# A change to a kernel

A Trainium2 kernel in Tile. Each change is traced through the code before it is run; then its result is given, and at the end why.

## The inputs

From the reference program:

~~~python
D_MODEL = 1024
BATCH = 1
SEQ = 1024
DEPTH = 2
HEAD_DIM = 64
M_HEADS = 4
M_DIM = 64
CONV_WIDTH = 4
CHUNK = 128
S_HEADS = 8
S_KV_HEADS = 2
WINDOW = 128
D_HEADS = 4
D_QK = 32
D_V = 64
Q_BLOCK = 128
ROPE_THETA = 10000.0
D_FF = 4 * D_MODEL
EPS = 1e-6
M_WIDTH = M_HEADS * M_DIM
S_WIDTH = S_HEADS * HEAD_DIM
S_KV_WIDTH = S_KV_HEADS * HEAD_DIM
D_QK_WIDTH = D_HEADS * 2 * D_QK
D_WIDTH = D_HEADS * D_V
MIX_WIDTH = M_WIDTH + S_WIDTH + D_WIDTH
SPLIT_SIZES = (M_WIDTH, M_WIDTH, M_WIDTH, M_WIDTH, M_HEADS, M_HEADS,
               S_WIDTH, S_KV_WIDTH, S_KV_WIDTH,
               D_QK_WIDTH, D_QK_WIDTH, D_WIDTH)
IN_WIDTH = sum(SPLIT_SIZES)
kernel_name = 'hybrid_mlstm_swa_diffattn_block'
_drawn_inputs = setup_inputs
def setup_inputs(seed: int = 0) -> dict:
    key = jax.random.key(seed)
    ks = jax.random.split(key, 21)
    f32 = jnp.float32
    def nrm(k, shape, scale):
        return jax.random.normal(k, shape, f32) * scale
    def gain(k, shape):
        return 1.0 + 0.02 * jax.random.normal(k, shape, f32)
    return {
        'x': jax.random.normal(ks[0], (BATCH, SEQ, D_MODEL), f32),
        'w_in': nrm(ks[1], (DEPTH, D_MODEL, IN_WIDTH), D_MODEL ** -0.5),
        'conv_w': nrm(ks[2], (DEPTH, CONV_WIDTH, 2 * M_WIDTH), CONV_WIDTH ** -0.5),
        'conv_b': nrm(ks[3], (DEPTH, 2 * M_WIDTH), 0.01),
        'i_bias': nrm(ks[4], (DEPTH, M_HEADS), 0.1),
        'f_bias': 3.0 + nrm(ks[5], (DEPTH, M_HEADS), 0.5),
        'm_norm_g': gain(ks[6], (DEPTH, M_WIDTH)),
        'sinks': nrm(ks[7], (DEPTH, S_HEADS), 0.5),
        'lam_q1': nrm(ks[8], (DEPTH, D_QK), 0.1),
        'lam_k1': nrm(ks[9], (DEPTH, D_QK), 0.1),
        'lam_q2': nrm(ks[10], (DEPTH, D_QK), 0.1),
        'lam_k2': nrm(ks[11], (DEPTH, D_QK), 0.1),
        'sub_g': gain(ks[12], (DEPTH, D_V)),
        'w_out': nrm(ks[13], (DEPTH, MIX_WIDTH, D_MODEL), MIX_WIDTH ** -0.5),
        'w_up': nrm(ks[14], (DEPTH, D_MODEL, D_FF), D_MODEL ** -0.5),
        'w_down': nrm(ks[15], (DEPTH, D_FF, D_MODEL), D_FF ** -0.5),
        'g_pre_mix': gain(ks[16], (DEPTH, D_MODEL)),
        'g_post_mix': gain(ks[17], (DEPTH, D_MODEL)),
        'g_pre_mlp': gain(ks[18], (DEPTH, D_MODEL)),
        'g_post_mlp': gain(ks[19], (DEPTH, D_MODEL)),
    }
def setup_inputs(seed=0):
    import zlib
    import numpy as np
    out = dict(_drawn_inputs(seed))
    spreads = {}
    factors = {'conv_b': 8.0,
     'i_bias': 64.0,
     'm_norm_g': 15.801,
     'sinks': 34.022,
     'sub_g': 13.056,
     'g_post_mix': 2.798,
     'g_pre_mlp': 3.265,
     'g_post_mlp': 3.481}
    for name, (base, spread) in spreads.items():
        noise = np.random.default_rng([zlib.crc32(name.encode()), seed]).standard_normal(out[name].shape)
        drawn = base * np.exp(spread * noise) if base else spread * noise
        out[name] = __import__('jax').numpy.asarray(drawn.astype(out[name].dtype))
    for name, factor in factors.items():
        out[name] = (out[name] * factor).astype(out[name].dtype)
    return out
~~~

## The kernel

This version passes the check below. Parts that the changes do not touch are left out, as marked.

~~~python
import math
from contextlib import ExitStack, nullcontext
import numpy as np
import concourse.bass as bass
import concourse.tile as tile
from concourse import mybir
from concourse._compat import with_exitstack
F32 = mybir.dt.float32
F32R = mybir.dt.float32r
BF16 = mybir.dt.bfloat16
AF = mybir.ActivationFunctionType
ALU = mybir.AluOpType
AX = mybir.AxisListType
P = 128
T = 1024
DM = 1024
DFF = 4096
DEPTH = 2
EPS = 1e-6
NEG = -1e30
POS = 1e30
NT = T // P
EARLY = 100000
PB_IB, PB_FB, PB_SINK, PB_MG, PB_SUBG, PB_LAM = 0, 4, 8, 16, 272, 336
PB_W = 464
@with_exitstack
def hybrid_kernel(ctx: ExitStack, tc: tile.TileContext, x_in, w_t, w_g, w_v, w_out, w_up, w_down,
                  pb, cv, gains, g_mlp, rope_t, masks, out):
    nc = tc.nc
    PSUM = bass.MemoryType.PSUM
    tc.cur_priority = 100000
    cst = ctx.enter_context(tc.tile_pool(name="cst", bufs=1))
    sm = ctx.enter_context(tc.tile_pool(name="sm", bufs=1))
    st = ctx.enter_context(tc.tile_pool(name="st", bufs=3))
    st8 = ctx.enter_context(tc.tile_pool(name="st8", bufs=5))
    pools = {}
    def pool(tag, bufs, space=None):
        kw = {} if space is None else {"space": space}
        pools[tag] = ctx.enter_context(tc.tile_pool(name="p_" + tag, bufs=bufs, **kw))
    pool("big", 6)
    pool("whl", 2)
    pool("wd", 4)
    pool("ws", 4)
    pool("e", 4)
    pool("at", 2)
    pool("pt", 2)
    pool("ev", 6)
    pool("raw", 2)
    pool("od", 3)
    pool("mo", 1)
    pool("do", 1)
    pool("mm", 2, PSUM)
    pool("ad", 2, PSUM)
    pool("as", 2, PSUM)
    pool("pvd", 1, PSUM)
    pool("pvs", 1, PSUM)
    dr = ctx.enter_context(tc.tile_pool(name="dr", bufs=2, space=bass.MemoryType.DRAM))
    nc.scalar.preload_act_table_set("natural_log_exp_and_others")
    def new(tag, shape, name, dt=F32):
        return pools[tag].tile(list(shape), dt, name=name, tag=tag)
    def BIG(name, dt=F32R):
        return new("big", (P, 4096), name, dt)
    def BIG3(name, dt=F32R):
        return BIG(name, dt).rearrange("p (t c) -> p t c", t=4)
    def EV(name, dt=F32, shape=(P, 512)):
        return new("ev", shape, name, dt)
    def PS(tag, name):
        return new(tag, (P, 512), name)
    def ahead(n):
        return tc.high_priority(offset=n) if n else nullcontext()
    def split(hi, lo, src):
        nc.scalar.copy(hi, src)
        nc.vector.tensor_sub(lo, src, hi.bitcast(F32))
    def load_w(hi, lo, src, step, gain=None):
        for c in range(0, hi.shape[1], step):
            with ahead(1000):
                r = new("raw", (P, step), "rw")
                nc.sync.dma_start(r, src[:, c:c + step])
            with ahead(1000):
                if gain is None:
                    split(hi[:, c:c + step], lo[:, c:c + step], r)
                    continue
                for j in range(step // P):
                    cs, rj, g = slice(c + j * P, c + j * P + P), r[:, j * P:j * P + P], gain[:, c // P + j:c // P + j + 1]
                    nc.scalar.activation(hi[:, cs], rj, AF.Copy, scale=g)
                    nc.vector.scalar_tensor_tensor(out=lo[:, cs], in0=rj, scalar=g, in1=hi[:, cs].bitcast(F32),
                                                   op0=ALU.mult, op1=ALU.subtract)
    x_tiles = {}
    def load_x(t):
        with ahead(5000):
            x_tiles[t] = new("e", (P, DM), "xt")
            nc.sync.dma_start(x_tiles[t], x_in[t * P:(t + 1) * P, :])
    load_x(0)
    mk = cst.tile([P, 5 * P], F32, name="mk")
# ... lines 95 to 100 left out
    jj = mk[:, 3 * P:4 * P]
    m_st = mk[:, 4 * P:5 * P]
    mdif = cst.tile([P, 512], F32, name="mdif")
    nc.vector.memset(mdif[:, 0:384], 0.0)
    nc.sync.dma_start(mdif[:, 384:512], masks[:, 6 * P:7 * P])
    m_swa = cst.tile([P, 2 * P], F32, name="m_swa")
    nc.sync.dma_start(m_swa, masks[:, 5 * P:7 * P])
    m_cur = m_swa[:, P:2 * P]
    mhalf = cst.tile([P, 8], F32, name="mhalf")
    nc.vector.memset(mhalf, -0.5)
    def rstd_of(ss, n, width):
        ms = st.tile([P, n], F32, name="ms", tag="ms")
        nc.vector.tensor_scalar(ms, ss, 1.0 / width, EPS, ALU.mult, ALU.add)
        rs = st.tile([P, n], F32, name="rs", tag="rs")
        nc.gpsimd.tensor_tensor(out=rs, in0=ms, in1=mhalf[:, 0:n], op=ALU.pow)
        return rs
    def rstd_row(src):
        junk = EV("junk", BF16, (P, 1024))
        ss = st.tile([P, 1], F32, name="ss", tag="ss")
        nc.scalar.activation(junk, src, AF.Square, accum_out=ss)
        return rstd_of(ss, 1, DM)
    def pre_norm_transpose(src, g, h, hT, lT, t):
        rs = rstd_row(src)
        if g is None:
            nc.scalar.activation(h, src, AF.Copy, scale=rs)
        else:
            scale_gain(h, src, rs, g)
        for b in range(2):
            tr = PS("as", "tr")
            for j in range(4):
                k = b * 4 + j
                nc.tensor.transpose(tr[:, j * P:(j + 1) * P], h[:, k * P:(k + 1) * P], ident)
            split(hT[:, t, b * 512:(b + 1) * 512], lT[:, t, b * 512:(b + 1) * 512], tr)
    def load_gain(dst, l, j):
        nc.scalar.dma_start(dst, gains[l, j:j + 1, :].partition_broadcast(P))
    def load_gain_halves(l, j):
        gs = []
        for hf in range(2):
            g = EV("gh")
            nc.scalar.dma_start(g, gains[l, j:j + 1, hf * 512:(hf + 1) * 512].partition_broadcast(P))
            gs.append(g)
        return gs
    def scale_gain(out, src, rs, g):
        if not isinstance(g, list):
            nc.vector.scalar_tensor_tensor(out=out, in0=src, scalar=rs, in1=g, op0=ALU.mult, op1=ALU.mult)
            return
        for hf in range(2):
            hs = slice(hf * 512, (hf + 1) * 512)
            nc.vector.scalar_tensor_tensor(out=out[:, hs], in0=src[:, hs], scalar=rs, in1=g[hf], op0=ALU.mult, op1=ALU.mult)
    hT = [BIG3(f"hT{i}") for i in range(2)]
    lT = [BIG3(f"lT{i}") for i in range(2)]
# ... lines 152 to 162 left out
    def first_norm(t):
        if t not in x_tiles:
            load_x(t)
        pre_norm_transpose(x_tiles[t], g0, x_tiles[t], hT[t // 4], lT[t // 4], t % 4)
    first_norm(0)
    x_cur = x_in
    for l in range(DEPTH):
        lam_init = 0.8 - 0.6 * math.exp(-0.3 * l)
        last_layer = l == DEPTH - 1
        pbt = sm.tile([P, PB_W], F32, name="pbt")
        nc.scalar.dma_start(pbt, pb[l:l + 1, :].partition_broadcast(P))
        cvt = sm.tile([P, 4, 5], F32, name="cvt")
        nc.scalar.dma_start(cvt, cv[l])
        lamp = EV("lamp", F32, (P, 2, 32))
        nc.vector.tensor_mul(lamp, pbt[:, PB_LAM:PB_LAM + 64].rearrange("p (a b) -> p a b", a=2),
                             pbt[:, PB_LAM + 64:PB_LAM + 128].rearrange("p (a b) -> p a b", a=2))
        lams = sm.tile([P, 2], F32, name="lams")
        nc.vector.tensor_reduce(out=lams, in_=lamp, axis=AX.X, op=ALU.add)
        lame = sm.tile([P, 2], F32, name="lame")
        nc.scalar.activation(lame, lams, AF.Exp)
        nlam = sm.tile([P, 1], F32, name="nlam")
        nc.vector.tensor_sub(nlam, lame[:, 1:2], lame[:, 0:1])
        nc.vector.tensor_scalar(nlam, nlam, -lam_init, None, ALU.add)
        nsk = sm.tile([P, 8], F32, name="nsk")
        nc.vector.tensor_scalar(nsk, pbt[:, PB_SINK:PB_SINK + 8], -1.0, None, ALU.mult)
        subg = pbt[:, PB_SUBG:PB_SUBG + 64]
        nc.vector.tensor_scalar(subg, subg, 1.0 - lam_init, None, ALU.mult)
        d_rope = [dr.tile([8, 16, 2, 2, T], F32, name=f"d_rope{i}") for i in range(2)]
        s_ropeq = dr.tile([8, 32, 2, 2, T], F32, name="s_ropeq")
        s_ropek = dr.tile([2, 32, 2, 2, T], F32, name="s_ropek")
        m_qk = dr.tile([NT, P, 4, P], F32, name="m_qk")
        m_v = dr.tile([T, 390], F32, name="m_v")
        m_g = dr.tile([T, 256], F32, name="m_g")
        m_rows = dr.tile([NT, 2, 4, P], F32, name="m_rows")
        x_mid = dr.tile([T, DM], F32, name="x_mid")
        x_new = dr.tile([T, DM], F32, name="x_new") if not last_layer else out
        def proj_tiles(*groups):
            wts = []
            for idx, _, _, _, wtag in groups:
                for i in idx:
                    if wtag == "whl":
                        w = new("whl", (P, 2, 1024), "wt", F32R)
                        hi, lo = w[:, 0], w[:, 1]
                    else:
                        hi, lo = (new(wt_, (P, 1024), "wt", F32R) for wt_ in wtag)
                    load_w(hi, lo, w_t[l, i], 512)
                    wts.append((hi, lo))
            for half in range(2):
                wi = iter(wts)
                for idx, evac, tables, rtag, _ in groups:
                    if tables is not None:
                        with ahead(1000):
                            tab = new(rtag[1], (P, 2, 512), "tab")
                            nc.sync.dma_start(tab, rope_t[tables, :, :, half * 512:(half + 1) * 512])
                    qs = []
                    for i in idx:
                        hi, lo = next(wi)
                        q = PS("mm", "pt")
                        n = 0
                        for k in range(8):
                            kc = slice(k * P, (k + 1) * P)
                            for a, b in ((hi[:, kc], hT[half][:, :, kc]), (hi[:, kc], lT[half][:, :, kc]),
                                         (lo[:, kc], hT[half][:, :, kc])):
                                nc.tensor.matmul(q, lhsT=a, rhs=b, start=n == 0, stop=n == 23)
                                n += 1
                        qs.append(q)
                        if tables is None:
                            with ahead(1000):
                                evac(i, half, q)
                    if tables is not None:
                        with ahead(1000):
                            evac(half, qs, tab, rtag[0])
        def hi_lo(r, store):
            hi = r[:, 0].bitcast(F32R)
            nc.scalar.copy(hi, r[:, 1])
            store(0)
            nc.vector.tensor_sub(r[:, 1], r[:, 1], r[:, 0])
            store(1)
# ... lines 241 to 269 left out
                def store(s_):
                    for x_ in range(2):
                        nc.sync.dma_start(d[:, :, x_, s_, hs].rearrange("h p n -> (h p) n"), r[x_ * 64:(x_ + 1) * 64, s_])
# ... lines 273 to 275 left out
        gi = sm.tile([P, 4, NT], F32, name="gi")
        gf = sm.tile([P, 4, NT], F32, name="gf")
# ... lines 278 to 281 left out
        def nat_mm(q, t, w_of, n):
            i = 0
            for k in range(8):
                lh = hT[t // 4][:, t % 4, k * P:(k + 1) * P]
                ll = lT[t // 4][:, t % 4, k * P:(k + 1) * P]
                wh, wl = w_of(k)
                for a, b in ((lh, wh), (lh, wl), (ll, wh)):
                    nc.tensor.matmul(q[:, 0:n], lhsT=a, rhs=b, start=i == 0, stop=i == 23)
                    i += 1
        def g2(t):
            q = PS("mm", "pg")
            nat_mm(q, t, lambda k: (wg[k][:, 0], wg[k][:, 1]), 392)
            with ahead(EARLY):
                nc.vector.tensor_add(gi[:, :, t], q[:, 0:4], pbt[:, PB_IB:PB_IB + 4])
                nc.vector.tensor_add(gf[:, :, t], q[:, 4:8], pbt[:, PB_FB:PB_FB + 4])
                qs_ = q[:, 8:136].rearrange("p (h c) -> p h c", h=2)
                vs = v6s[:, t].rearrange("p (h c) -> p h c", h=2)
                split(vs[:, :, 0:64], vs[:, :, 64:128], qs_)
                qd_ = q[:, 136:392].rearrange("p (h c) -> p h c", h=4)
                split(v6d[:, t, :, 0:64], v6d[:, t, :, 64:128], qd_)
        def sc32(name):
            return sm.tile([P, 32], F32, name=name)
        def v3(a):
            return a.rearrange("p (h c) -> p h c", h=4)
        em, ws, dec, u_g = sc32("em"), sc32("ws"), sc32("dec"), sc32("u_g")
        def gating():
# ... lines 308 to 311 left out
            def tmp(n=1):
                o = next(free)
                for _ in range(n - 1):
                    next(free)
                return gt_[:, o:o + 32 * n]
# ... lines 317 to 342 left out
            for h in range(4):
                nc.vector.tensor_tensor_scan(out=mpv[:, h, 1:], data0=rep[:, 1, h], data1=rep[:, 0, h], initial=0.0,
                                             op0=ALU.max, op1=ALU.add)
            mprev = mpv[:, :, 0:NT]
            mbig = tmp()
# ... lines 348 to 350 left out
            nmx = tmp()
            nc.vector.tensor_scalar(nmx, mx_g, -1.0, None, ALU.mult)
            amp = tmp()
            nc.vector.tensor_add(v3(amp), mprev, v3(nmx))
            nc.vector.tensor_add(em, bcum[:, 0], mx_g)
            nc.vector.tensor_scalar(em, em, -87.0, None, ALU.max)
            nc.scalar.activation(em, em, AF.Exp, scale=-1.0)
            nc.vector.tensor_sub(ws, u_g, mbig)
            nc.scalar.activation(ws, ws, AF.Exp)
            nc.vector.tensor_sub(v3(dec), mprev, v3(mbig))
            nc.scalar.activation(dec, dec, AF.Exp)
            prw = PS("as", "prw")
            nc.tensor.transpose(prw[0:32, 0:P], nmx, ident)
            nc.tensor.transpose(prw[0:32, P:2 * P], amp, ident)
            rows = EV("rows", F32, (32, 2, P))
            nc.vector.tensor_copy(rows.rearrange("p a c -> p (a c)"), prw[0:32, 0:2 * P])
            for a in range(2):
                for h in range(4):
                    nc.sync.dma_start(m_rows[:, a, h if a == 0 else (h % 2) * 2 + h // 2, :], rows[h * NT:(h + 1) * NT, a])
        dst = {}
        d_out = new("do", (P, 2, T), "do")
        def diff_load(h, hf):
            ks = []
            if hf == 0:
                k_ = new("wd", (P, 2, 512), "ks", F32R)
                src = d_rope[1][2 * h:2 * h + 2, :, :, :, 0:512]
                nc.sync.dma_start(k_[0:32].bitcast(F32), src[:, :, :, 0].rearrange("m p x n -> (p x) m n"))
                nc.sync.dma_start(k_[32:96].bitcast(F32), src.rearrange("m p x s n -> (p x s) m n"))
                ks = [k_[:, m] for m in range(2)]
            else:
                for m in range(2):
                    k_ = new("wd", (P, T), "ks", F32R)
                    src = d_rope[1][2 * h + m]
                    nc.sync.dma_start(k_[0:32].bitcast(F32), src[:, :, 0].rearrange("p x n -> (p x) n"))
                    nc.sync.dma_start(k_[32:96].bitcast(F32), src.rearrange("p x s n -> (p x s) n"))
                    ks.append(k_)
            q_ = new("wd", (P, 2, 512), "qs", F32R)
            src = d_rope[0][2 * h:2 * h + 2, :, :, :, hf * 512:(hf + 1) * 512]
            nc.sync.dma_start(q_[0:32].bitcast(F32), src[:, :, :, 1].rearrange("m p x n -> (p x) m n"))
            nc.sync.dma_start(q_[32:96].bitcast(F32), src.rearrange("m p x s n -> (p x s) m n"))
            return ks, q_
        drd = {}
        def dtag(k, h, g):
            return "as" if h * 4 + g < 11 and k >= 2 else "ad"
        def diff1(h, g, opnd, i):
            ks, qs = opnd
            es = dst.setdefault((h, g), [])
            if i == 0:
                drd[h, g] = st8.tile([P, 2, 2], F32, name="rd", tag="rd")
            rd = drd[h, g][:, i]
            q = 2 * g + i
            L = (q + 1) * P
            nch = (L + 511) // 512
            den = st.tile([P, 2], F32, name="den", tag="den")
            emap = []
            for m in range(2):
                e = new("e", (P, T), "e")
                nb = st.tile([P, 2], F32, name="nb", tag="nb")
# ... lines 409 to 423 left out
            r1 = st.tile([P, 1], F32, name="r1", tag="r1")
# ... lines 425 to 429 left out
        def diff2(h, g):
            es = dst[h, g]
            pv = PS("pvd", "pv")
            for kp in range(g + 1):
                tr = PS(dtag(2, h, g), "trd")
                for j in range(2):
                    kb = 2 * kp + j
                    for i in range(2):
# ... lines 438 to 440 left out
                        else:
                            nc.vector.memset(o, 0.0)
                at = new("at", (P, 2, 512), "at", F32R)
                split(at[:, 0], at[:, 1], tr)
                for j in range(2):
                    kb = 2 * kp + j
                    for s in range(2):
                        nc.tensor.matmul(pv[:, 0:256], lhsT=v6d[:, kb, h], rhs=at[:, s, j * 256:(j + 1) * 256],
                                         start=kb == 0 and s == 0, stop=kb == 2 * g + 1 and s == 1)
            ot = new("od", (P, 256), "ot")
            nc.scalar.copy(ot, pv[:, 0:256])
            dst[h, g] = ot
        def diff3(h, g):
            ot = dst[h, g]
            nat = PS(dtag(3, h, g), "nat")
            for i in range(2):
                nc.tensor.matmul(nat[:, i * P:(i + 1) * P], lhsT=ot[:, i * P:(i + 1) * P], rhs=jj, start=True, stop=True)
            ss = st.tile([P, 2], F32, name="ss2", tag="ss2")
            on = new("od", (P, 256), "on")
            for i in range(2):
                nc.scalar.activation(on[:, 128 + i * 64:192 + i * 64], nat[:, i * P:i * P + 64], AF.Square,
                                     scale=drd[h, g][:, i, 0:1], accum_out=ss[:, i:i + 1])
            rs = rstd_of(ss, 2, 64)
            nc.gpsimd.tensor_mul(rs, rs, drd[h, g][:, :, 0])
            for i in range(2):
                nc.vector.scalar_tensor_tensor(out=on[:, i * 64:(i + 1) * 64], in0=nat[:, i * P:i * P + 64],
                                               scalar=rs[:, i:i + 1], in1=subg, op0=ALU.mult, op1=ALU.mult)
            dst[h, g] = on
        def diff4(h, g):
            on = dst[h, g]
            tb = PS(dtag(4, h, g), "tb")
            for i in range(2):
                nc.tensor.transpose(tb[0:64, i * P:(i + 1) * P], on[:, i * 64:(i + 1) * 64], ident)
            nc.scalar.copy(d_out[(h % 2) * 64:(h % 2) * 64 + 64, h // 2, g * 256:(g + 1) * 256], tb[0:64, 0:256])
        mxs = {}
        def mx_tile(grp, t):
            if (grp, t) not in mxs:
                mxs[grp, t] = new("e", (P, 2, 4, P), "mxl", F32R)
            return mxs[grp, t]
        sst = {}
        sop = {}
        ptn = [0]
        def swa_load(kv, hf):
# ... lines 484 to 499 left out
        def swa1(kv, i):
            if i % 4 == 0:
                swa_load(kv, i // 4)
            kk, qq = sop["k"], sop["q"]
            nsink = nsk[:, kv * 4:kv * 4 + 4]
            k0 = max(i - 1, 0) * P
            n = P if i == 0 else 2 * P
            mask = m_cur if i == 0 else m_swa
            e = new("pt", (P, 4, 256), "es")
            sst[kv, i] = e
            nb = st.tile([P, 4], F32, name="nb4", tag="nb4")
            es_ = st.tile([P, 4], F32, name="es4", tag="es4")
            den = st.tile([P, 4], F32, name="den4", tag="den4")
            for pr in range(2):
                sp = PS("as", "ss")
                pp = slice(pr * 2, pr * 2 + 2)
                for m in range(2):
                    o = sp[:, m * 256:(m + 1) * 256]
                    for s in range(2):
                        nc.tensor.matmul(o, lhsT=qq[pr][:, m, (i % 4) * P:(i % 4 + 1) * P],
                                         rhs=kk[s][:, k0:k0 + 256], start=s == 0, stop=s == 1)
                for m in range(2):
                    hh = pr * 2 + m
                    c0 = m * 256
                    nc.vector.tensor_tensor_reduce(out=e[:, hh, 0:n], in0=sp[:, c0:c0 + n], in1=mask, scale=1.0,
                                                   scalar=3e38, op0=ALU.add, op1=ALU.min, accum_out=nb[:, hh:hh + 1])
                nc.vector.tensor_tensor(out=nb[:, pp], in0=nb[:, pp], in1=nsink[:, pp], op=ALU.min)
                for hh in range(pp.start, pp.stop):
                    nc.scalar.activation(e[:, hh, 0:n], e[:, hh, 0:n], AF.Exp, bias=nb[:, hh:hh + 1],
                                         scale=-1.0, accum_out=den[:, hh:hh + 1])
            nc.vector.tensor_sub(es_, nb, nsink)
            nc.scalar.activation(es_, es_, AF.Exp)
            nc.vector.tensor_add(den, den, es_)
            nc.vector.reciprocal(den, den)
            for hh in range(4):
                if hh == 0:
                    nc.scalar.activation(e[:, hh, 0:n], e[:, hh, 0:n], AF.Copy, scale=den[:, hh:hh + 1])
                else:
                    nc.vector.tensor_scalar(e[:, hh, 0:n], e[:, hh, 0:n], den[:, hh:hh + 1], None, ALU.mult)
        def swa2(kv, i):
            e = sst[kv, i]
            pv = PS("pvs", "pvs")
            nb_ = 1 if i == 0 else 2
            for j in range(nb_):
                kb = i if i == 0 else i - 1 + j
                tr = PS("as", "trs")
                for hh in range(4):
                    nc.tensor.transpose(tr[:, hh * P:(hh + 1) * P], e[:, hh, j * P:(j + 1) * P], ident)
                pt = sb_pt[ptn[0] % 2]
                ptn[0] += 1
                split(pt[:, 0], pt[:, 1], tr)
                for s in range(2):
                    nc.tensor.matmul(pv, lhsT=v6s[:, kb, kv * P:(kv + 1) * P], rhs=pt[:, s],
                                     start=j == 0 and s == 0, stop=j == nb_ - 1 and s == 1)
            y = EV("ys", F32, (64, 512))
            nc.scalar.copy(y, pv[64:128])
            y4 = y.rearrange("p (a b c) -> p a b c", a=2, b=2)
            p4 = pv.rearrange("p (a b c) -> p a b c", a=2, b=2)
            yy = EV("yy", F32, (P, 2, P))
            for b in range(2):
                nc.vector.tensor_add(yy[b * 64:(b + 1) * 64], y4[:, :, b, :], p4[0:64, :, b, :])
            mx = mx_tile(kv, i)
            k0 = 2 if kv == 0 else 0
            split(mx[:, 0, k0:k0 + 2], mx[:, 1, k0:k0 + 2], yy)
        zprev = {}
        def sigmoid(s, y):
            nc.vector.tensor_scalar(s, y, -44.0, None, ALU.max)
            nc.scalar.activation(s, s, AF.Exp, scale=-1.0)
            nc.scalar.activation(s, s, AF.Ln, bias=1.0)
            nc.scalar.activation(s, s, AF.Exp, scale=-1.0)
        def conv_evac(i, half, q):
            j = i - 9
            z = EV("z", F32, (P, 515))
            if half == 0:
                nc.gpsimd.memset(z[:, 0:3], 0.0)
            else:
                nc.scalar.copy(z[:, 0:3], zprev[j])
            nc.scalar.copy(z[:, 3:515], q)
            y = EV("yc")
            nc.scalar.activation(y, q, AF.Identity, scale=cvt[:, j, 3:4], bias=cvt[:, j, 4:5])
            if half == 0:
                zp = sm.tile([P, 3], F32, name=f"zp{j}")
                nc.scalar.copy(zp, z[:, 512:515])
                zprev[j] = zp
            for w in range(3):
# ... lines 585 to 594 left out
        def nat_group(idx, evac):
            wv = []
            for j in range(2):
                w = new("whl", (P, 2, 1024), "wv", F32R)
                load_w(w[:, 0], w[:, 1], w_v[l, idx, :, 1024 * j:1024 * j + 1024], 512)
                wv.append(w.rearrange("p s (k c) -> p s k c", k=4))
            for t in range(NT):
                q = PS("mm", "pn")
                nat_mm(q, t, lambda k: (wv[k // 4][:, 0, k % 4], wv[k // 4][:, 1, k % 4]), 256)
                with ahead(1000):
                    evac(t, q[:, 0:256])
        def mv_evac(t, q):
            y = EV("mv")[:, 0:390]
            y4 = y.rearrange("p (a b n) -> p a b n", a=2, b=3)
            nc.gpsimd.memset(y4[:, :, 1], 0.0)
            nc.gpsimd.memset(y4[:, :, 0:3:2, 64:65], 1.0)
            nc.scalar.copy(y4[:, :, 0:3:2, 0:64], q.rearrange("p (a b n) -> p a b n", a=2, b=2))
            nc.sync.dma_start(m_v[t * P:(t + 1) * P, :], y)
        def mo_evac(t, q):
            y = EV("mo")[:, 0:256]
            sigmoid(y, q)
            nc.vector.tensor_mul(y, y, pbt[:, PB_MG:PB_MG + 256])
            nc.sync.dma_start(m_g[t * P:(t + 1) * P, :], y)
        mst = {}
        def mlstm_init():
            b0 = BIG("mb0", F32)
            b1 = BIG("mb1", F32)
            mst["qk"] = [b0[:, j * 512:(j + 1) * 512].rearrange("p (j n) -> p j n", j=4) for j in range(2)]
            mst["qbd"] = [b0[:, 1024 + j * 512:1536 + j * 512].rearrange("p (a b n) -> p a b n", a=2, b=2) for j in range(2)]
            mst["rb"] = [b0[:, 2048 + j * 512:2560 + j * 512].rearrange("p (h n) -> p h n", h=4) for j in range(2)]
            mst["v1"] = [b0[:, 3072 + j * 390:3462 + j * 390].rearrange("p (a b n) -> p a b n", a=2, b=3) for j in range(2)]
            mst["ai"] = [b1[:, j * 256:(j + 1) * 256].rearrange("p (a n) -> p a n", a=2) for j in range(2)]
            mst["wk"] = [b1[:, 512 + j * 256:768 + j * 256].rearrange("p (h n) -> p h n", h=4) for j in range(2)]
            mst["sg"] = [b1[:, 1024 + j * 256:1280 + j * 256] for j in range(2)]
            mst["hm"] = [b1[:, 1536 + j * 512:2048 + j * 512].rearrange("p (s h n) -> p s h n", s=2, h=4) for j in range(2)]
            mst["out"] = new("mo", (P, 2, T), "mo")
            mst["stt"] = b1[:, 3072:3332].rearrange("p (a b n) -> p a b n", a=2, b=2)
            nc.gpsimd.memset(mst["stt"], 0.0)
            for j in range(2):
                for b in range(2):
                    nc.gpsimd.memset(mst["qbd"][j][(1 - b) * 64:(2 - b) * 64, :, b, :], 0.0)
        def mlstm1(c):
            cc = slice(c * P, (c + 1) * P)
            qk, qbd, rb, v1, ai, sg = (mst[n][c % 2] for n in ("qk", "qbd", "rb", "v1", "ai", "sg"))
            nc.sync.dma_start(qk, m_qk[c])
            for b in range(2):
                nc.gpsimd.tensor_copy(qbd[b * 64:(b + 1) * 64, :, b, :], qk[b * 64:(b + 1) * 64, 0:2])
            nc.sync.dma_start(rb, m_rows[c, 0].partition_broadcast(P))
            nc.sync.dma_start(v1.rearrange("p a b n -> p (a b n)"), m_v[cc, :])
            nc.sync.dma_start(sg, m_g[cc, :])
            if c > 0:
                for b in range(2):
                    nc.sync.dma_start(ai[b * 64:(b + 1) * 64], m_rows[c, 1, 2 * b:2 * b + 2].partition_broadcast(64))
                nc.scalar.activation(ai, ai, AF.Exp)
                nc.vector.tensor_mul(ai, ai, qk[:, 0:2])
            nc.vector.tensor_add(rb, rb, m_st.unsqueeze(1).broadcast_to([P, 4, P]))
            for h in range(4):
                nc.scalar.activation(rb[:, h], rb[:, h], AF.Exp, bias=v3(u_g)[:, h, c:c + 1])
            sp = PS("ad", "spm")
            for p_ in range(2):
                nc.tensor.matmul(sp[:, p_ * 256:(p_ + 1) * 256], lhsT=qk[:, 2 + p_],
                                 rhs=qbd[:, p_].rearrange("p b n -> p (b n)"), start=True, stop=True)
            nc.vector.tensor_mul(rb, rb, sp.rearrange("p (h n) -> p h n", h=4))
            if c < NT - 1:
                kn = PS("ad", "kn")
                for p_ in range(2):
                    nc.tensor.transpose(kn[:, p_ * P:(p_ + 1) * P], qk[:, 2 + p_], ident)
                nc.vector.tensor_mul(mst["wk"][c % 2], kn[:, 0:256].rearrange("p (h n) -> p h n", h=4),
                                     v3(ws)[:, :, c:c + 1].broadcast_to([P, 4, 64]))
        def mlstm2(c):
            rb, v1, ai, wk, hm, sg = (mst[n][c % 2] for n in ("rb", "v1", "ai", "wk", "hm", "sg"))
            stt = mst["stt"]
            nat = PS("pvd", "natm")
            for p_ in range(2):
# ... lines 669 to 672 left out
                for b in range(2):
                    nc.tensor.matmul(o, lhsT=rb[:, p_ * 2 + b], rhs=v1[:, p_, b:b + 2].rearrange("p b n -> p (b n)"),
                                     start=c == 0 and b == 0, stop=b == 1)
            if c < NT - 1:
# ... lines 677 to 681 left out
                for p_ in range(2):
                    for b in range(2):
                        rr = slice(b * 64, b * 64 + 64)
                        nc.vector.scalar_tensor_tensor(out=stt[rr, p_, b], in0=stt[rr, p_, b],
                                                       scalar=v3(dec)[rr, p_ * 2 + b, c:c + 1],
                                                       in1=dl[rr, p_ * 130 + b * 65:p_ * 130 + b * 65 + 65],
                                                       op0=ALU.mult, op1=ALU.add)
            natv = nat[:, 0:260].rearrange("p (h n) -> p h n", h=4)
            dn = st.tile([P, 4], F32, name="dn", tag="dn")
            nc.scalar.activation(dn, natv[:, :, 64], AF.Abs)
            nc.vector.tensor_max(dn, dn, v3(em)[:, :, c])
            nc.vector.reciprocal(dn, dn)
            ss = st.tile([P, 4], F32, name="ss4", tag="ss4")
            nc.vector.tensor_mul(hm[:, 0], natv[:, :, 0:64], dn.unsqueeze(2).broadcast_to([P, 4, 64]))
            nc.scalar.activation(hm[:, 1], hm[:, 0], AF.Square)
            nc.vector.tensor_reduce(out=ss, in_=hm[:, 1], axis=AX.X, op=ALU.add)
            rs = rstd_of(ss, 4, 64)
            nc.vector.tensor_mul(hm[:, 0], hm[:, 0], rs.unsqueeze(2).broadcast_to([P, 4, 64]))
            nc.vector.tensor_mul(hm[:, 0], hm[:, 0], sg.rearrange("p (h n) -> p h n", h=4))
        def mlstm3(c):
            hm = mst["hm"][c % 2]
            tb = PS("ad", "tbm")
            for p_ in range(2):
                nc.tensor.transpose(tb[:, p_ * P:(p_ + 1) * P],
                                    hm[:, 0, 2 * p_:2 * p_ + 2].rearrange("p h n -> p (h n)"), ident)
            nc.scalar.copy(mst["out"][:, :, c * P:(c + 1) * P], tb[:, 0:256].rearrange("p (k n) -> p k n", k=2))
        mix_kt = (6, 7, 2, 3, 4, 5, 0, 1)
        def out_group(k0, slots, first, fin):
            wo = []
            nk = 4
            for k in range(nk):
                if slots[k] == "whl":
                    w = new("whl", (P, 2, DM), "wo", F32R)
                    hi, lo = w[:, 0], w[:, 1]
                else:
                    hi = new(slots[k], (P, DM), "woh", F32R)
                    lo = new(slots[k], (P, DM), "wol", F32R)
                kt = mix_kt[k0 + k]
                load_w(hi, lo, w_out[l, kt * P:(kt + 1) * P, :], 512)
                wo.append((hi, lo))
            for t in range(NT):
                ts = slice(t * P, (t + 1) * P)
                mx = mxs[k0 // 4, t]
                with ahead(EARLY):
                    ks, src = (slice(0, 2), d_out) if k0 == 0 else (slice(2, 4), mst["out"])
                    split(mx[:, 0, ks], mx[:, 1, ks], src[:, :, ts])
                for n in range(2):
                    q = PS("mm", "po")
                    i = 0
                    for k in range(nk):
                        for a, b in ((0, 0), (0, 1), (1, 0)):
                            nc.tensor.matmul(q, lhsT=mx[:, a, k], rhs=wo[k][b][:, n * 512:(n + 1) * 512],
                                             start=i == 0, stop=i == 3 * nk - 1)
                            i += 1
                    a = acc[t // 4][:, t % 4, n * 512:(n + 1) * 512]
                    with ahead(EARLY):
                        if first:
                            nc.scalar.copy(a, q)
                        else:
                            nc.vector.tensor_add(a, a, q)
                if fin is not None:
                    with ahead(1000):
                        fin(t)
        def sdest(i):
            return (s_ropek, 0) if i == 8 else (s_ropeq, (i - 4) * P)
        def e_diff():
            steps = [(h, g) for h in range(4) for g in range(4)]
            ops = {}
            for i in range(len(steps) + 3):
                if i < len(steps):
                    h, g = steps[i]
                    if g % 2 == 0:
                        ops[g // 2] = diff_load(h, g // 2)
                    diff1(h, g, ops[g // 2], 0)
                if 1 <= i <= len(steps):
                    diff2(*steps[i - 1])
                if i < len(steps):
                    diff1(h, g, ops[g // 2], 1)
                if 2 <= i <= len(steps) + 1:
                    diff3(*steps[i - 2])
                if 3 <= i:
                    diff4(*steps[i - 3])
                yield
        def e_swa():
            ssteps = [(kv, i) for kv in range(2) for i in range(NT)]
            for i in range(len(ssteps) + 1):
                if i < len(ssteps):
                    swa1(*ssteps[i])
                if i >= 1:
                    swa2(*ssteps[i - 1])
                yield
        def e_mlstm():
            mlstm_init()
            for c in range(NT + 2):
                if c < NT:
                    mlstm1(c)
                if 1 <= c <= NT:
                    mlstm2(c - 1)
                if c >= 2:
                    mlstm3(c - 2)
                yield
        def run(*gens):
            def pri(g, n):
                it = iter(g)
                while True:
                    with ahead(n):
                        try:
                            next(it)
                        except StopIteration:
                            return
                    yield
# ... lines 793 to 802 left out
        def get_acc():
            acc.extend(BIG3(f"acc{i}", F32) for i in range(2))
        def p_d():
            proj_tiles(((0, 1), rope_pair(d_rope[0], 0, 8, True), 0, ("e", "at"), "whl"),
                       ((2, 3), rope_pair(d_rope[1], 0, 8), 1, ("e", "at"), ("wd", "ws")))
# ... lines 808 to 825 left out
        def p_s():
            proj_tiles(((8,), rope_single(s_ropek), 3, ("ws", "pt"), "whl"))
            proj_tiles(((4, 5), rope_pair(s_ropeq, 0, 4), 2, ("ws", "pt"), "whl"))
            proj_tiles(((6, 7), rope_pair(s_ropeq, 4, 4), 2, ("ws", "pt"), "whl"))
        def p_m():
            proj_tiles(((9, 10), conv_evac, None, None, "whl"))
            proj_tiles(((11, 12), conv_evac, None, None, "whl"))
        def p_g1():
            nat_group(0, mv_evac)
            nat_group(1, mo_evac)
# ... lines 836 to 845 left out
        get_acc()
        out_group(0, ("whl", "whl", "wd", "wd"), True, None)
        g_post = new("at", (P, DM), "g_post")
        load_gain(g_post, l, 1)
        gk = sm.tile([P, 8], F32, name="gk")
        nc.scalar.dma_start(gk, g_mlp[l])
        h2 = [BIG3(f"h2T{i}") for i in (0, 2, 1, 3)]
        h2 = [h2[0], h2[2], h2[1], h2[3]]
        x_src = x_cur
        def post_mix(t):
            a = acc[t // 4][:, t % 4, :]
            xt = new("pt", (P, DM), "xt2")
            nc.sync.dma_start(xt, x_src[t * P:(t + 1) * P, :])
            ag = new("at", (P, DM), "ag")
            nc.vector.tensor_mul(ag, a, g_post)
            rs = rstd_row(a)
            nc.vector.scalar_tensor_tensor(out=xt, in0=ag, scalar=rs, in1=xt, op0=ALU.mult, op1=ALU.add)
            nc.sync.dma_start(x_mid[t * P:(t + 1) * P, :], xt)
            pre_norm_transpose(xt, None, a, h2[t // 4], h2[2 + t // 4], t % 4)
        out_group(4, ("ws", "ws", "wd", "wd"), False, post_mix)
        acc2 = [BIG3(f"acm{i}", F32) for i in range(2)]
        if not last_layer:
            n_hT = [BIG3(f"hT{i}") for i in range(2)]
            n_lT = [BIG3(f"lT{i}") for i in range(2)]
        def up(w, us, half):
            q = PS("mm", "pu")
            n = 0
            for k in range(8):
                kc = slice(k * P, (k + 1) * P)
                for a, b in ((0, 0), (0, 2), (1, 0)):
                    nc.tensor.matmul(q, lhsT=w[:, a, kc], rhs=h2[b + half][:, :, kc], start=n == 0, stop=n == 23)
                    n += 1
            r = EV("r")
            nc.scalar.activation(r, q, AF.Relu)
            hs = slice(half * 512, (half + 1) * 512)
            nc.scalar.activation(us[0][:, hs], r, AF.Square)
            nc.vector.tensor_mul(r, r, r)
            nc.vector.tensor_sub(us[1][:, hs], r, us[0][:, hs].bitcast(F32))
        utag = ("e", "e", "e", "e", "at", "at", "pt", "pt")
        ptag = ("ad", "ad", "pvd", "pvs")
        ffs = [list(range(c * 4, c * 4 + 4)) for c in range(8)]
        for c in range(len(ffs)):
            final = c == len(ffs) - 1
            nf = len(ffs[c])
            U = []
            W = []
# ... lines 892 to 901 left out
            D = []
# ... lines 903 to 916 left out
            def down_mm(q, t, n, f, i):
                for a, b in ((0, 0), (0, 1), (1, 0)):
                    nc.tensor.matmul(q, lhsT=U[f][a][:, t * P:(t + 1) * P], rhs=D[f][b][:, n * 512:(n + 1) * 512],
                                     start=i == 0, stop=i == 3 * nf - 1)
                    i += 1
                return i
            def down_evac(q, t, n):
                a = acc2[t // 4][:, t % 4, n * 512:(n + 1) * 512]
                with ahead(EARLY if final else 0):
                    if c == 0:
                        nc.scalar.copy(a, q)
                    else:
                        nc.vector.tensor_add(a, a, q)
                if final and n == 1:
                    with ahead(EARLY):
                        post_mlp(t)
# ... lines 933 to 970 left out
def _rope_tables():
    pos = np.arange(T, dtype=np.float32)
    out = np.empty((4, P, 2, T), np.float32)
    for w, d in ((0, 32), (2, 64)):
        half = d // 2
        inv = np.power(10000.0, (-np.arange(half, dtype=np.float32) * np.float32(2.0) / np.float32(d)).astype(np.float64))
        inv = inv.astype(np.float32)
        ang = (inv[np.arange(P) % half][:, None] * pos[None, :]).astype(np.float64)
        for j, v in enumerate((np.cos(ang), np.sin(ang))):
            out[w, :, j, :] = (-(d ** -0.5) * v).astype(np.float32)
            out[w + 1, :, j, :] = v.astype(np.float32)
    return out
def _masks():
    r = np.arange(P)[:, None]
    c = np.arange(P)[None, :]
    m = np.zeros((P, 7, P), np.float32)
    m[:, 0] = r == c
    m[:, 1] = r <= c
    m[127, 2] = 1.0
    m[:, 3] = (c < 64) & ((r % 64) == c)
    m[:, 4] = np.where(r <= c, 0.0, NEG)
    m[:, 5] = np.where(c > r, 0.0, POS)
    m[:, 6] = np.where(c <= r, 0.0, POS)
    return m.reshape(P, 7 * P)
# ... lines 995 to 1002 left out
    def halves(cols, d):
        c = cols.reshape(-1, 2, d // 2)
        return [c[:, 0].reshape(-1), c[:, 1].reshape(-1)]
# ... lines 1006 to 1028 left out
_INS = ["x", "w_t", "w_g", "w_v", "w_out", "w_up", "w_down", "pb", "cv", "gains", "g_mlp", "rope", "masks"]
def kernel(**inputs):
# ... lines 1031 to 1035 left out
    for name in _INS:
        a = lay[name]
        arrays[f"in_{name}_dram"] = a
        args.append(nc.dram_tensor(f"in_{name}_dram", a.shape, mybir.dt.from_np(a.dtype), kind="ExternalInput").ap())
    args.append(nc.dram_tensor("out_0_dram", (T, DM), F32, kind="ExternalOutput").ap())
# ... lines 1041 to 1045 left out
~~~

## The check

Each version is built for the chip and then run in the instruction-level simulator with its race detector on. The run must end, and the outputs must be finite and agree with the reference within bounds. A version can fail by a data race, a semaphore race, a deadlock, NaN or inf, wrong values, a read of memory that it has not written, or a refusal by the build. The simulator fills memory that was never written with NaN and refuses most reads of bytes that still belong to an earlier tile. Tile gives a tile its slot at its first write; tiles of one tag take their slots in the order in which the code first writes them, while other ready work may be reordered; a deadlock over slots is found when the kernel is built.

## Change 1, to the kernel above

~~~diff
--- before.py
+++ after.py
@@ -71,10 +71,10 @@
     def split(hi, lo, src):
         nc.scalar.copy(hi, src)
         nc.vector.tensor_sub(lo, src, hi.bitcast(F32))
-    def load_w(hi, lo, src, step, gain=None):
+    def load_w(hi, lo, src, step, gain=None, stage="raw"):
         for c in range(0, hi.shape[1], step):
             with ahead(1000):
-                r = new("raw", (P, step), "rw")
+                r = new(stage, (P, step), "rw")
                 nc.sync.dma_start(r, src[:, c:c + step])
             with ahead(1000):
                 if gain is None:
@@ -108,17 +108,16 @@
     m_cur = m_swa[:, P:2 * P]
     mhalf = cst.tile([P, 8], F32, name="mhalf")
     nc.vector.memset(mhalf, -0.5)
-    def rstd_of(ss, n, width):
-        ms = st.tile([P, n], F32, name="ms", tag="ms")
-        nc.vector.tensor_scalar(ms, ss, 1.0 / width, EPS, ALU.mult, ALU.add)
+    def rstd_of(ss, n, eps=EPS):
         rs = st.tile([P, n], F32, name="rs", tag="rs")
-        nc.gpsimd.tensor_tensor(out=rs, in0=ms, in1=mhalf[:, 0:n], op=ALU.pow)
+        nc.gpsimd.tensor_scalar(rs, ss, eps, None, ALU.add)
+        nc.gpsimd.tensor_tensor(out=rs, in0=rs, in1=mhalf[:, 0:n], op=ALU.pow)
         return rs
     def rstd_row(src):
         junk = EV("junk", BF16, (P, 1024))
         ss = st.tile([P, 1], F32, name="ss", tag="ss")
-        nc.scalar.activation(junk, src, AF.Square, accum_out=ss)
-        return rstd_of(ss, 1, DM)
+        nc.scalar.activation(junk, src, AF.Square, scale=1.0 / 32.0, accum_out=ss)
+        return rstd_of(ss, 1)
     def pre_norm_transpose(src, g, h, hT, lT, t):
         rs = rstd_row(src)
         if g is None:
@@ -186,7 +185,7 @@
         nsk = sm.tile([P, 8], F32, name="nsk")
         nc.vector.tensor_scalar(nsk, pbt[:, PB_SINK:PB_SINK + 8], -1.0, None, ALU.mult)
         subg = pbt[:, PB_SUBG:PB_SUBG + 64]
-        nc.vector.tensor_scalar(subg, subg, 1.0 - lam_init, None, ALU.mult)
+        nc.vector.tensor_scalar(subg, subg, 1.0 - lam_init, 8.0, ALU.mult, ALU.mult)
         d_rope = [dr.tile([8, 16, 2, 2, T], F32, name=f"d_rope{i}") for i in range(2)]
         s_ropeq = dr.tile([8, 32, 2, 2, T], F32, name="s_ropeq")
         s_ropek = dr.tile([2, 32, 2, 2, T], F32, name="s_ropek")
@@ -460,7 +459,7 @@
             for i in range(2):
                 nc.scalar.activation(on[:, 128 + i * 64:192 + i * 64], nat[:, i * P:i * P + 64], AF.Square,
                                      scale=drd[h, g][:, i, 0:1], accum_out=ss[:, i:i + 1])
-            rs = rstd_of(ss, 2, 64)
+            rs = rstd_of(ss, 2, 64 * EPS)
             nc.gpsimd.tensor_mul(rs, rs, drd[h, g][:, :, 0])
             for i in range(2):
                 nc.vector.scalar_tensor_tensor(out=on[:, i * 64:(i + 1) * 64], in0=nat[:, i * P:i * P + 64],
@@ -527,9 +526,9 @@
                 for hh in range(pp.start, pp.stop):
                     nc.scalar.activation(e[:, hh, 0:n], e[:, hh, 0:n], AF.Exp, bias=nb[:, hh:hh + 1],
                                          scale=-1.0, accum_out=den[:, hh:hh + 1])
-            nc.vector.tensor_sub(es_, nb, nsink)
+            nc.gpsimd.tensor_sub(es_, nb, nsink)
             nc.scalar.activation(es_, es_, AF.Exp)
-            nc.vector.tensor_add(den, den, es_)
+            nc.gpsimd.tensor_add(den, den, es_)
             nc.vector.reciprocal(den, den)
             for hh in range(4):
                 if hh == 0:
@@ -647,7 +646,7 @@
                     nc.sync.dma_start(ai[b * 64:(b + 1) * 64], m_rows[c, 1, 2 * b:2 * b + 2].partition_broadcast(64))
                 nc.scalar.activation(ai, ai, AF.Exp)
                 nc.vector.tensor_mul(ai, ai, qk[:, 0:2])
-            nc.vector.tensor_add(rb, rb, m_st.unsqueeze(1).broadcast_to([P, 4, P]))
+            nc.gpsimd.tensor_add(rb, rb, m_st.unsqueeze(1).broadcast_to([P, 4, P]))
             for h in range(4):
                 nc.scalar.activation(rb[:, h], rb[:, h], AF.Exp, bias=v3(u_g)[:, h, c:c + 1])
             sp = PS("ad", "spm")
@@ -693,11 +692,11 @@
             nc.vector.reciprocal(dn, dn)
             ss = st.tile([P, 4], F32, name="ss4", tag="ss4")
             nc.vector.tensor_mul(hm[:, 0], natv[:, :, 0:64], dn.unsqueeze(2).broadcast_to([P, 4, 64]))
-            nc.scalar.activation(hm[:, 1], hm[:, 0], AF.Square)
+            nc.scalar.activation(hm[:, 1], hm[:, 0], AF.Square, scale=0.125)
             nc.vector.tensor_reduce(out=ss, in_=hm[:, 1], axis=AX.X, op=ALU.add)
-            rs = rstd_of(ss, 4, 64)
+            rs = rstd_of(ss, 4)
+            nc.gpsimd.tensor_mul(hm[:, 0], hm[:, 0], sg.rearrange("p (h n) -> p h n", h=4))
             nc.vector.tensor_mul(hm[:, 0], hm[:, 0], rs.unsqueeze(2).broadcast_to([P, 4, 64]))
-            nc.vector.tensor_mul(hm[:, 0], hm[:, 0], sg.rearrange("p (h n) -> p h n", h=4))
         def mlstm3(c):
             hm = mst["hm"][c % 2]
             tb = PS("ad", "tbm")
@@ -717,7 +716,7 @@
                     hi = new(slots[k], (P, DM), "woh", F32R)
                     lo = new(slots[k], (P, DM), "wol", F32R)
                 kt = mix_kt[k0 + k]
-                load_w(hi, lo, w_out[l, kt * P:(kt + 1) * P, :], 512)
+                load_w(hi, lo, w_out[l, kt * P:(kt + 1) * P, :], 512, stage="ev")
                 wo.append((hi, lo))
             for t in range(NT):
                 ts = slice(t * P, (t + 1) * P)
@@ -739,9 +738,13 @@
                             nc.scalar.copy(a, q)
                         else:
                             nc.vector.tensor_add(a, a, q)
+                            if n == 0:
+                                ag = new("at", (P, DM), "ag")
+                            hs = slice(n * 512, (n + 1) * 512)
+                            nc.gpsimd.tensor_mul(ag[:, hs], a, g_post[:, hs])
                 if fin is not None:
                     with ahead(1000):
-                        fin(t)
+                        fin(t, ag)
         def sdest(i):
             return (s_ropek, 0) if i == 8 else (s_ropeq, (i - 4) * P)
         def e_diff():
@@ -852,12 +855,10 @@
         h2 = [BIG3(f"h2T{i}") for i in (0, 2, 1, 3)]
         h2 = [h2[0], h2[2], h2[1], h2[3]]
         x_src = x_cur
-        def post_mix(t):
+        def post_mix(t, ag):
             a = acc[t // 4][:, t % 4, :]
             xt = new("pt", (P, DM), "xt2")
             nc.sync.dma_start(xt, x_src[t * P:(t + 1) * P, :])
-            ag = new("at", (P, DM), "ag")
-            nc.vector.tensor_mul(ag, a, g_post)
             rs = rstd_row(a)
             nc.vector.scalar_tensor_tensor(out=xt, in0=ag, scalar=rs, in1=xt, op0=ALU.mult, op1=ALU.add)
             nc.sync.dma_start(x_mid[t * P:(t + 1) * P, :], xt)
~~~

### Trace

1. The hunks, in order.
 - `load_w`: new argument `stage`, default `"raw"`, picks the staging tag.
 - `rstd_of`: width and the `ms` tile go; an epsilon add and the pow both run on GpSimd, in place in `rs`. `rstd_row` squares with `scale=1.0 / 32.0`.
 - `subg`: extra factor 8.0. `diff3`: `rstd_of(ss, 2, 64 * EPS)`.
 - `swa1`: the `es_` subtract and the `den` add move to GpSimd.
 - `mlstm1`: the mask add on `rb` moves to GpSimd.
 - `mlstm2`: square scaled by 0.125; the `sg` multiply moves to GpSimd, ahead of the `rs` multiply.
 - `out_group`: staging tag `ev`; `ag` (tag `at`) is made and written in halves on GpSimd. `post_mix` receives `ag`.

2. Arithmetic of the norms. The row form was (sum/1024 + EPS)^-0.5. Now each term is (x/32)^2 = x^2/1024, so `ss` is already the mean and `rstd_of(ss, 1)` adds the default EPS. In `mlstm2`, 0.125^2 = 1/64 and the reduce covers 64 columns: the mean again. In `diff3`, (ss + 64·EPS)^-0.5 equals (64·(ss/64 + EPS))^-0.5, which is one eighth of the old value. The 8 in `subg` restores it: `1.0 - lam_init, 8.0, ALU.mult, ALU.mult`. `subg` is a view of `pbt[:, 272:336]`, and the only printed consumer is `in1=subg` in `diff3`. All three agree.

3. Are there other callers with the old signature? The printed callers are `rstd_row`, `diff3` and `mlstm2`, and all three are changed. `post_mlp` is left out; a direct three-argument call with a width there would be read as an epsilon. Nothing printed shows one, and the full-row helper `rstd_row` keeps its signature, so the printed lines give no fault.

4. GpSimd operands. The Trainium skill's PSUM page says GpSimd cannot access PSUM. Operand by operand: `ss` and `rs` are `st` tiles; `mhalf` is from `cst`; `nb`, `es_`, `den` are `st`; `nsink` is a slice of `nsk` in `sm`; `rb` is a slice of `mb0`; `m_st` is in `mk`; `hm` and `sg` are slices of `mb1`; `a` is a slice of `acc`, a `big` tile; `g_post` and `ag` are `at`. None is PSUM. In `out_group` the PSUM tile `q` is still added by `nc.vector.tensor_add(a, a, q)`, and GpSimd reads only `a`. In `diff3` the PSUM tile `nat` remains with ScalarE and VectorE. The operands are legal in memory placement.

5. Order in `rstd_of`. The add writes `rs`, the pow reads and rewrites it, both on Pool. The skill's GPSIMD page warns that consecutive Pool instructions are no barrier between cores reading another core's partitions. Here both touch the same partitions elementwise, so core k reads its own 16; besides, Tile records the read-after-write on the tile and emits what is needed. Before it, `ss` comes from ScalarE's `accum_out` or VectorE's reduce, a tracked cross-engine edge. `ss` of `diff3` has two columns written by two activations; both precede the add in code. Closed.

6. `swa1`, first and later trips. For pair 0 and pair 1, `nb[:, pp]` is clamped on VectorE; after both, all four columns of `nb` are written, and GpSimd subtracts `nsink`. ScalarE exponentiates `es_`, GpSimd adds it to `den` whose four columns ScalarE's `accum_out` wrote, VectorE takes the reciprocal. At each hop the writers come before the reader in code. The `st` rotation of 3 for these tags is unchanged.

7. `mlstm1`: `rb` is filled by the `m_rows` DMA, then GpSimd adds `m_st` broadcast over the four heads, then four ScalarE Exps read it. The broadcast is a step of 0 in a free dimension, while dim 0 remains the partition. At c = 2 the DMA rewrites the slot of c = 0, whose last readers are `mlstm2(0)`'s matmuls, issued during trip c = 1. The edge is tracked in the same way for a GpSimd writer. No failure.

8. `mlstm2`: could the in-place `hm[:, 0]` multiply by `sg` spoil the statistic? ScalarE's Square reads `hm[:, 0]` earlier in code into `hm[:, 1]`; the GpSimd write is a write after read of that tile, so it waits. VectorE then multiplies by `rs`, after the GpSimd result. h·sg·rs is h·rs·sg up to rounding. `sg` is reloaded at c + 2, after this reader in code.

9. Slots of `at` (2). `g_post` takes one after group 0. Group 4 makes `ag` at each t: n = 0 writes columns 0 to 511, n = 1 writes 512 to 1023, so all 1024 are written before `in0=ag`. At t = 0, `ag` takes the second slot. At t = 1, the new `ag` needs the slot released by the `xt` update of t = 0. Does that update depend on anything from t = 1? It needs `rs` (row square of `a` at t = 0, Pool add and pow), `xt` from `pt`, and `ag(0)`: all of t = 0. The EARLY priority cannot force a cycle, because the t = 1 multiply has no slot until that release, which itself follows the Pool pow of t = 0. The last trip, t = 7, ends `g_post` and `ag`; the MLP's two `at` tiles in `utag` come later in code. No cycle.

10. Overwriting `a`. `pre_norm_transpose(xt, None, a, ...)` writes the normed row over `a`. The two GpSimd reads of `a` at this t precede it in code and are tracked; moreover `xt` itself needs `ag`. In group 0, `first` is True and `fin` is None, so neither `ag` nor the not yet assigned `g_post` is evaluated. In group 4, `g_post` is set and DMA-loaded before the call, and `fin(t, ag)` matches `post_mix(t, ag)`.

11. Staging in `ev` (6 slots). Each group makes 4 × 2 = 8 tiles of 512 fp32, 2048 bytes, smaller than the 515-column `z`, so no slot grows. Could a staged tile block an earlier consumer? Group 0's splits need two `whl` tiles and four `wd` tiles, held by earlier projection and attention work; the `ev` tiles for that work are first written earlier in code. Group 4's `wd` targets wait for group 0's matmuls, which read `mx`, `wo` and `acc` and need no later `ev` tile. `junk` of `post_mix` comes after all eight stagings, and each of those frees after its split. The body of `run` is left out, yet it precedes these calls in code.

12. Ranking: no certain fault found. The riskiest new access is `ag` in the single remaining `at` slot, closed by `in0=ag` at t depending only on trip t; next is the unseen `post_mlp`. The forecast is a pass.

Verdict before the run: it passes the check (chance of passing: 90 in 100).

### Result

The version deadlocked.

~~~text
DeadlockException: Deadlock detected!
Tile gk_16230 (needed by I-16231, InstDMACopy from kernel.py::854) is waiting for a slot of tag 'gk' (without tag= or offset=, a tile's tag is its name) of pool 'sm' (bufs=1); all of that tag's slots are held by gk_5470.
Tile rw_6058 (needed by I-6059, InstDMACopy from kernel.py::78) is waiting for a slot of tag 'raw' of pool 'p_raw' (bufs=2); all of that tag's slots are held by rw_6035, rw_6045.
Tile mxl_4269 (needed by I-5348, InstTensorCopy from kernel.py::72) is waiting for a slot of tag 'e' of pool 'p_e' (bufs=4); all of that tag's slots are held by mxl_3927, mxl_3986, mxl_4093, mxl_4156.
Tile nsk_11087 (needed by I-11088, InstTensorScalarPtr from kernel.py::186) is waiting for a slot of tag 'nsk' (without tag= or offset=, a tile's tag is its name) of pool 'sm' (bufs=1); all of that tag's slots are held by nsk_183.
Tile yy_4724 (needed by I-4725, InstTensorTensor from kernel.py::559) is waiting for a slot of tag 'ev' of pool 'p_ev' (bufs=6); all of that tag's slots are held by ys_4722, yy_4266, yy_4379, yy_4438, yy_4561, yy_4611.
Tile pvs_4816 (needed by I-4824, InstMatmult from kernel.py::551) is waiting for a slot of tag 'pvs' (without tag= or offset=, a tile's tag is its name) of pool 'p_pvs' (bufs=1); all of that tag's slots are held by pvs_4703.
Tile ss_4960 (needed by I-4961, InstMatmult from kernel.py::518) is waiting for a slot of tag 'as' of pool 'p_as' (bufs=2); all of that tag's slots are held by trs_4880, trs_4889.
If the tiles on a line above must be live at the same time, raise bufs= for their tag or give some of them another tag.
  line 1042, in kernel: with tile.TileContext(nc) as tc:
~~~

## Trying a fix

The `mxl` tiles of `e` and the `yy` tiles of `ev` form the cycle; the other waits look like consequences. All four `e` slots hold `mxl_3927` to `mxl_4156`, the first four tiles of `swa2` with kv 0. They are released only by the matmuls of `out_group(0, ...)`. The fifth, `mxl_4269`, waits, so the split that reads `yy_4266` cannot finish. Later steps fill `ev` with four more `yy` tiles and `ys_4722`, and `yy_4724` waits. The group 0 matmuls need `wo`, which `stage="ev"` now stages in `ev` tiles that stand behind `yy_4724` in code order. Step 11 missed this. Group 0 needs staging outside `ev`. `first` marks that group, so it can return to `raw` while group 4, behind at most four blocked `yy` tiles, keeps `ev`.

~~~diff
--- before.py
+++ after.py
@@ -717,5 +717,5 @@
                     lo = new(slots[k], (P, DM), "wol", F32R)
                 kt = mix_kt[k0 + k]
-                load_w(hi, lo, w_out[l, kt * P:(kt + 1) * P, :], 512, stage="ev")
+                load_w(hi, lo, w_out[l, kt * P:(kt + 1) * P, :], 512, stage="raw" if first else "ev")
                 wo.append((hi, lo))
             for t in range(NT):
~~~

Group 0 again loads its weights without an `ev` slot, so its matmuls release the `mxl` tiles and the `yy` tiles drain. For group 4, only the `yy` tiles of kv 1, trips 4 to 7, can wait for its own matmuls. They hold four of six `ev` slots, leaving two for eight stagings that pass one after another. No tile grows. The remaining risk is a left-out `ev` user between these calls, or `post_mlp` calling `rstd_of` with a width. Chance of passing: 83 in 100.

The patched version passed the check.

The run confirms that the staging of group 0 closed the cycle; the patched version was not run on a chip. It does not test the count of four waiting `yy` tiles in the group 4 phase, which rests partly on left-out lines. The patch cures the fault for the check. It gives up the move to `ev` for group 0 alone, whose loads share the two `raw` slots again; group 4 and the other hunks stay.

## Why change 1 failed

The rule that decides the case is that tiles of one tag get their slots in the order of their first writes in the code. It comes from the terms of the check, and a priority does not lift it.

Before the change the staged weights of group 0 stood in `raw`, a tag that no `swa2` trip writes. Group 0 could load its weights and run its matmuls while `ev` was full, and those matmuls then freed the `e` slots.

On a chip. The build stops while the instructions are being ordered, so no program exists and nothing reaches a chip.

The trace in hindsight. Step 11 went wrong: "Could a staged tile block an earlier consumer?" It asked about destinations `whl` and `wd` and the size of a staged tile. That earlier `ev` tiles are first written earlier was taken as reassurance, and whether those tiles could be released was never examined. For group 4 it wrote that group 0's matmuls "need no later `ev` tile". That holds for tiles later than group 4's staging, but it leaves out that they need `wo`, which is split from group 0's own `rw` tiles, now in `ev` behind the `yy` tiles. The same sentence lists `acc` among what those matmuls read; they read `mx` and `wo`, and `acc` receives the copy of `q` afterwards.

The printed code had it: `pool("e", 4)` against eight `mx_tile(kv, i)` per kv; `new("e", (P, 2, 4, P), "mxl", F32R)`, released only after `out_group` reads `mx[:, a, k]`; and `EV("ys", F32, (64, 512))` and `EV("yy", F32, (P, 2, P))` in the tag that the staging had joined.

Step 12 repeated the miss by naming `ag` as the riskiest access. The slot argument of step 9 and the norm arithmetic of step 2 hold, and the patched version passed with both hunks in place.

To carry over. When a tile moves to another tag, list the earlier tiles of that tag that may still be held or waiting at that point, and ask whether their release depends on a result that the moved tile itself feeds.
